# A change to a kernel

A Trainium2 kernel in raw Bass. Each change is traced through the code before it is run; then its result is given, and at the end why.

## The inputs

From the reference program:

~~~python
D_MODEL = 1024
BATCH = 1
SEQ = 128
DEPTH = 2
DEC_BATCH = 1
DEC_SEQ = 128
PAST_LEN = 128
GRID_W = 64
MIX_WIDTH = D_MODEL
HEAD_DIM = 64
ATT_WIDTH = MIX_WIDTH // 2
N_ATT_HEADS = ATT_WIDTH // HEAD_DIM
N_KV_HEADS = N_ATT_HEADS // 4
ML_WIDTH = MIX_WIDTH - ATT_WIDTH
N_ML_HEADS = 4
ML_HEAD_DIM = ML_WIDTH // N_ML_HEADS
MLSTM_CHUNK = 64
Q_BLOCK = 128
ROPE_BASE = 10000.0
N_EXPERTS = 16
N_EXPERT_GROUPS = 4
EXPERTS_PER_GROUP = N_EXPERTS // N_EXPERT_GROUPS
TOP_K = 2
D_EXPERT = 512
EPS = 1e-6
IN_WIDTHS = (ATT_WIDTH, N_KV_HEADS * HEAD_DIM, N_KV_HEADS * HEAD_DIM,
             ML_WIDTH, ML_WIDTH, ML_WIDTH, ML_WIDTH, 2 * N_ML_HEADS, 2 * N_ML_HEADS)
D_IN = sum(IN_WIDTHS)
kernel_name = 'hybrid_mlstm_gqa_grouped_moe_diffusion_step'
_drawn_inputs = setup_inputs
def setup_inputs(seed: int = 0) -> dict:
    key = jax.random.key(seed)
    ks = jax.random.split(key, 26)
    nrm = lambda k, shape, s=1.0: jax.random.normal(k, shape, jnp.float32) * s
    L = DEPTH
    return {
        'x_prompt': nrm(ks[0], (BATCH, SEQ, D_MODEL)),
        'x_sample': nrm(ks[1], (DEC_BATCH, DEC_SEQ, D_MODEL)),
        'c': nrm(ks[2], (DEC_BATCH, D_MODEL)),
        'cache_k': nrm(ks[3], (DEC_BATCH, L, PAST_LEN, N_KV_HEADS, HEAD_DIM)),
        'cache_v': nrm(ks[4], (DEC_BATCH, L, PAST_LEN, N_KV_HEADS, HEAD_DIM)),
        'state_C': nrm(ks[5], (DEC_BATCH, L, 2, N_ML_HEADS, ML_HEAD_DIM, ML_HEAD_DIM), 0.3),
        'state_n': nrm(ks[6], (DEC_BATCH, L, 2, N_ML_HEADS, ML_HEAD_DIM), 0.3),
        'state_m': nrm(ks[7], (DEC_BATCH, L, 2, N_ML_HEADS), 0.5),
        'c_ctx': nrm(ks[8], (D_MODEL,)),
        'w_mod': nrm(ks[9], (L, D_MODEL, 6 * D_MODEL), 0.5 * D_MODEL ** -0.5),
        'b_mod': nrm(ks[10], (L, 6 * D_MODEL), 0.02),
        'g_mix': 1.0 + nrm(ks[11], (L, D_MODEL), 0.1),
        'g_ffn': 1.0 + nrm(ks[12], (L, D_MODEL), 0.1),
        'w_in': nrm(ks[13], (L, D_MODEL, D_IN), D_MODEL ** -0.5),
        'b_igate': nrm(ks[14], (L, 2, N_ML_HEADS), 0.1),
        'b_fgate': jnp.linspace(3.0, 6.0, N_ML_HEADS, dtype=jnp.float32) + nrm(ks[15], (L, 2, N_ML_HEADS), 0.1),
        'g_q': 1.0 + nrm(ks[16], (L, HEAD_DIM), 0.1),
        'g_k': 1.0 + nrm(ks[17], (L, HEAD_DIM), 0.1),
        'g_mh': 1.0 + nrm(ks[18], (L, ML_WIDTH), 0.1),
        'w_out': nrm(ks[19], (L, MIX_WIDTH, D_MODEL), MIX_WIDTH ** -0.5),
        'w_router': nrm(ks[20], (D_MODEL, N_EXPERTS), D_MODEL ** -0.5),
        'b_router': nrm(ks[21], (N_EXPERTS,), 0.01),
        'w_e_gate': nrm(ks[22], (L, N_EXPERTS, D_MODEL, D_EXPERT), D_MODEL ** -0.5),
        'w_e_up': nrm(ks[23], (L, N_EXPERTS, D_MODEL, D_EXPERT), D_MODEL ** -0.5),
        'w_e_down': nrm(ks[24], (L, N_EXPERTS, D_EXPERT, D_MODEL), D_EXPERT ** -0.5),
    }
def setup_inputs(seed=0):
    import zlib
    import numpy as np
    out = dict(_drawn_inputs(seed))
    spreads = {}
    factors = {'g_q': 5.595, 'state_m': 2.681}
    for name, (base, spread) in spreads.items():
        noise = np.random.default_rng([zlib.crc32(name.encode()), seed]).standard_normal(out[name].shape)
        drawn = base * np.exp(spread * noise) if base else spread * noise
        out[name] = __import__('jax').numpy.asarray(drawn.astype(out[name].dtype))
    for name, factor in factors.items():
        out[name] = (out[name] * factor).astype(out[name].dtype)
    return out
~~~

## The kernel

This version passes the check below. Parts that the changes do not touch are left out, as marked.

~~~python
from collections import deque
from contextlib import ExitStack
import numpy as np
import concourse.bass as bass
from concourse import mybir
F32 = mybir.dt.float32
I32 = mybir.dt.int32
BF16 = mybir.dt.bfloat16
ALU = mybir.AluOpType
ACT = mybir.ActivationFunctionType
AX_X = mybir.AxisListType.X
P = 128
D = 1024
KD = D // P
DEPTH = 2
NB = 2
TOK = NB * P
GRID_W = 64
HD = 64
NQ = 8
NKV = 2
MH = 4
MD = 128
ML = MH * MD
E = 16
GROUPS = 4
F = 512
KF = F // P
EPS = 1e-6
ROPE_BASE = 10000.0
SLOTS = 32
PLACES = NB * SLOTS
PAIRS = E // 2
QUADS = E // 4
QW4 = 4 * SLOTS
MOD = 6 * D
MODC = MOD // P
QW = (NQ + NKV) * HD
# ... lines 39 to 47 left out
C_ID, C_KEEP, C_COS, C_SIN, C_IOTA, C_TIE, C_SELG, C_SELR, C_END = (
# ... lines 49 to 59 left out
    half = HD // 2
# ... lines 61 to 74 left out
SECTION_CHUNKS = {(l, s): (16 * s, 16) for l in range(DEPTH) for s in range(3)}
# ... lines 76 to 82 left out
def last_section(l):
    return later_sections(l)[-1]
# ... lines 85 to 87 left out
LATE = KD * P
# ... lines 89 to 93 left out
def bank_plan():
# ... lines 95 to 97 left out
    def put(key, bank, signalled=True):
        plan[key] = (bank, uses[bank], fulls[bank])
        uses[bank] += 1
        fulls[bank] += signalled
# ... lines 102 to 108 left out
    for l in range(DEPTH):
# ... lines 110 to 137 left out
        at = [0]
# ... lines 139 to 162 left out
            put((("logits", b), l), 4 + b)
# ... lines 164 to 175 stand in the diff
            if pair % 2 == 1 and pair < PAIRS - 1:
                for i in range(4):
                    put((("gather", pair // 2 + 1, i), l), i % 2)
# ... lines 179 to 188 stand in the diff
def weight_plan():
# ... lines 190 to 192 left out
    def put(key):
        slot = order.popleft()
        plan[key] = (slot, uses.get(slot, 0), last.get(slot))
        uses[slot] = uses.get(slot, 0) + 1
        last[slot] = key
        order.append(slot)
# ... lines 199 to 224 left out
def build(nc, t):
    banks, weights = bank_plan(), weight_plan()
    with ExitStack() as ctx:
        def sem(name):
            return ctx.enter_context(nc.semaphore(name))
        def sb(name, shape, dt=F32, where=ctx):
            return where.enter_context(nc.sbuf_tensor(name, shape, dt))
        ps = [ctx.enter_context(nc.psum_tensor(f"ps{i}", [P, 512], F32)) for i in range(8)]
        ring = sb("ring", [P, RING, KD * WB])
# ... lines 234 to 236 left out
        xT = sb("xT", [P, KD, TOK])
        cT = sb("cT", [P, KD * NB + 30])
        cols = sb("cols", [P, DEPTH, ROWS_L])
        modc = sb("modc", [P, 2, MODC, NB])
# ... lines 241 to 247 left out
        C0 = sb("C0", [P, 2 * MH, MD + 1])
# ... lines 249 to 261 left out
        zeros = sb("zeros", [P, 1], BF16)
        count_i = sb("count_i", [P, DEPTH], I32)
        hT = sb("hT", [P, KD, TOK])
        ident = cst[:, C_ID:C_ID + P]
# ... lines 266 to 292 left out
        on = qkr[:, :, 0:NQ * HD]
        inter_s = hT.ap().rearrange("p k t -> p (k t)")[:, MH * TOK:MH * TOK + 6 * (MD + 1)].rearrange("p (n d e) -> p n d e", n=3, d=2)
        with ExitStack() as experts:
# ... lines 296 to 299 left out
            ye = sb("ye", [P, NB, D], where=experts)
# ... lines 301 to 310 left out
        gpick = lists[:, 4:8, :].rearrange("p k t -> p (k t)").rearrange("p (q b c) -> p q b c", q=QUADS, b=NB)
        hidT = ex[:, :].rearrange("p (k c) -> p k c", k=KF)
        scat = lists[:, 4:8, :]
        early = ye[:, :, :].rearrange("p b d -> p (b d)")
        awr = early[:, 0:(KD * NB + 1) * E]
        lr = early[:, 512:512 + TOK]
# ... lines 317 to 326 stand in the diff
        conde = prob[:, 1280:1280 + NB * KD].rearrange("p (b k) -> p b k", b=NB)
        bank_full = [sem(f"bank_full{i}") for i in range(8)]
        bank_read = [sem(f"bank_read{i}") for i in range(8)]
        slot_landed = [sem(f"slot_landed{i}") for i in range(OVER + 1)]
        mod_read = sem("mod_read")
        dve_step, act_step = sem("dve_step"), sem("act_step")
        const_in, x_in, cond_in, rows_in, small_in = (sem(n) for n in (
            "const_in", "x_in", "cond_in", "rows_in", "small_in"))
        gate_in = sem("gate_in")
        layer_in, state_out = sem("layer_in"), sem("state_out")
# ... lines 337 to 347 stand in the diff
                "spill_turn", "spill_landed", "spill_pick", "spill_gathered", "spill_in", "spill_hidden", "spill_exp",
                "spill_silu", "spill_act", "spill_turned", "spill_cols", "spill_down", "spill_back"))
        y_out, kv_out, m0_clear, eps_set = sem("y_out"), sem("kv_out"), sem("m0_clear"), sem("eps_set")
        first_read, last_half = sem("first_read"), sem("last_half")
        front_in = [sem(f"{g}_front_in") for g in HALVED]
        sum_step, late_step = sem("sum_step"), sem("late_step")
        def full(eng, key):
            bank, _, n = banks[key]
            eng.wait_ge(bank_full[bank], n + 1)
            return ps[bank]
        def taken(eng, *keys):
            for key in keys:
                bank, n, _ = banks[key]
                eng.wait_ge(bank_read[bank], n + 1)
        def free(key):
            return bank_read[banks[key][0]]
        def mod_row(l, s):
            n = section_slots(l, s)
            return ring[:, weights["mod", l, s, n - 1][0], 0:n * P]
# ... lines 367 to 381 left out
        def slot_space(slot):
# ... lines 383 to 392 stand in the diff
            return slot_space(SPILL_SLOTS[k])
# ... lines 394 to 403 left out
        def _(sp):
# ... lines 405 to 415 left out
            def was_read(key):
                if key[0] == "mod":
                    _, ml, ms, i = key
# ... lines 419 to 421 left out
                    if ms == 1 and i < section_slots(ml, ms) - 1:
                        sp.wait_ge(sum_step, sum_steps(ml) + 2 * NB * (i + 1))
                    elif ms == 3 and i < section_slots(ml, ms) - 1:
                        pass
# ... lines 426 to 432 stand in the diff
                    expert_read(*key[1:])
                else:
                    full(sp, ((key[0], 1), key[1]))
            def load_section(l, s, *which):
                first, chunks = SECTION_CHUNKS[l, s]
# ... lines 438 to 471 left out
            for l in range(DEPTH):
# ... lines 473 to 509 left out
                with sp.If(largest(sp, l) > SLOTS):
# ... lines 511 to 514 left out
                    with sp.Fori(0, E) as e:
                        sp.wait_ge(spill_turn[l], SPILLS * e + 1)
                        for k, w in enumerate((w_gate, w_up, w_down)):
# ... lines 518 to 528 stand in the diff
            def begin(key):
                bank, n, _ = banks[key]
                if n > 0:
                    pe.wait_ge(bank_read[bank], n)
                return ps[bank]
            def done(key, ins):
                ins.then_inc(bank_full[banks[key][0]], 1)
# ... lines 536 to 543 left out
            def late_rows(l, s):
                bank = begin(("modrow", l, s)) if s == 3 else ps[banks["modrow", l, s][0]]
                pe.wait_ge(late_step, NB * KD * (l + (s == 3)))
                for b in range(NB):
                    for g in range(4):
                        mm = pe.matmul(bank[32 * g:32 * g + 32, 0:LATE // 4], latelone[:, 31 - b:63 - b],
                                       latesum[b][:, g * LATE // 4:(g + 1) * LATE // 4], start=(s == 3 and b == 0), stop=(b == NB - 1),
                                       skip_group_check=s != 3)
                if s == 3:
                    done(("modrow", l, s), mm)
            def rows_past_late(l, s, *ks):
# ... lines 555 to 557 left out
                if 0 in ks:
                    pe.matmul(bank[:, :], zeros[:, :].broadcast_to([P, P]), zeros[:, :].broadcast_to([P, 512]), start=True, stop=False,
                              skip_group_check=True)
# ... lines 561 to 599 left out
            def section_columns(l, s):
                taken(pe, ("modrow", l, s))
                bank = begin(("modcol", l, s))
                for j in range(section_slots(l, s)):
                    mm = pe.transpose(bank[:, j * P:(j + 1) * P], mod_row(l, s)[:, j * P:(j + 1) * P], ident)
                done(("modcol", l, s), mm)
# ... lines 606 to 632 left out
            def warm(key, n, width=512):
                begin(key)
                for _ in range(n):
                    pe.matmul(ps[banks[key][0]][:, 0:width], zeros[:, :].broadcast_to([P, P]), zeros[:, :].broadcast_to([P, width]), start=True, stop=True)
# ... lines 637 to 677 left out
            for l in range(DEPTH):
# ... lines 679 to 942 left out
                fill = last_section(l)
                for i in range(4):
# ... lines 945 to 958 left out
                    if i == 2 and l + 1 < DEPTH:
                        rows_past_late(*fill, *FILLER[0])
                pe.wait_ge(part_ready, l + 1)
# ... lines 962 to 967 stand in the diff
                pe.wait_ge(sdot_ready, l + 1)
# ... lines 969 to 972 left out
                for b in range(NB):
                    taken(pe, (("logits", b), l))
                    mm = pe.matmul(bank[:, b * E:(b + 1) * E], lr[:, b * P:(b + 1) * P], cst[:, C_SELR:C_SELR + E],
                                   start=False, stop=(b == NB - 1), skip_group_check=True)
                done(("router", l), mm)
# ... lines 978 to 984 stand in the diff
                    if b == 1:
                        pe.wait_ge(h_p, HP_STEPS * l + (4, 6)[half])
                    if i != 2:
                        pe.wait_ge(h_a, HA_STEPS * l + 8 + (4, 8, None, 10)[i])
                    turned_rows = bank[:, :].rearrange("p (k q) -> p q k", k=KD)
                    for k in range(4):
                        mm = pe.transpose(turned_rows[:, 16 * k:16 * k + 16, :], h2[:, 4 * half + k, b * P:(b + 1) * P],
                                          ident.rearrange("p (q k) -> p q k", k=KD))
                    done((("tok", i), l), mm)
# ... lines 994 to 1002 left out
# ... lines 1003 to 1011 stand in the diff
# ... lines 1012 to 1040 left out
                def down(p):
                    w = [landed(("expert", l, p, 4 + j)).rearrange("p (k n) -> p k n", k=KF) for j in range(2)]
                    taken(pe, (("turn", p), l))
                    for part in range(2 if p == PAIRS - 1 else 1):
# ... lines 1045 to 1047 left out
                        for half in range(2):
                            key = (("down", p, half), l)
# ... lines 1050 to 1056 stand in the diff
                            if ks[-1] == KF - 1:
                                done(key, mm)
                def sums(b, dj):
                    return ps[4 + 2 * b + dj // 4][:, (dj % 4) * P:(dj % 4 + 1) * P]
# ... lines 1061 to 1067 left out
                def scatter_pair(p, lo, hi):
                    for dj in range(lo, hi):
                        if dj % 4 == 0:
                            taken(pe, (("down", p, dj // 4), l))
                        for b in range(NB):
                            r = slice(PLACES * b, PLACES * b + PLACES)
                            mm = pe.matmul(sums(b, dj), ye[r, p % 2, dj * P:(dj + 1) * P], scat[r, p // 2, p % 2 * P:(p % 2 + 1) * P],
# ... lines 1075 to 1080 stand in the diff
                        bank = begin((("scat", q), l))
# ... lines 1082 to 1090 left out
                def clear_sums():
                    for i in range(4):
                        taken(pe, (("scat", i), l))
                        begin((("y", i), l))
                        pe.matmul(ps[4 + i][:, :], zeros[:, :].broadcast_to([P, P]), zeros[:, :].broadcast_to([P, 512]), start=True, stop=False,
                                  skip_group_check=True)
                limit = []
                def pair(p):
                    q = p // 2
# ... lines 1100 to 1107 stand in the diff
                        scatter_quad(q - 1, 0, 4)
# ... lines 1109 to 1122 stand in the diff
                taken(pe, *[(("tok", i), l) for i in range(4)])
# ... lines 1124 to 1130 left out
                def spill(e, c):
                    n = SPILLS * e + c + 1
                    pe.wait_ge(spill_pick[l], n)
                    for k in range(KD):
                        for b in range(NB):
# ... lines 1136 to 1142 stand in the diff
                    for u in range(2):
# ... lines 1144 to 1153 left out
                    pe.wait_ge(spill_cols[l], n)
# ... lines 1155 to 1183 stand in the diff
            act.preload_act_table_set("natural_log_exp_and_others")
            for l in range(DEPTH):
                act.dma_start(rowsin[0:MODC, l, :], t["b_mod"][l].rearrange("(k c) -> k c", c=P)).then_inc(rows_in, 16)
# ... lines 1187 to 1192 left out
            for r in range(4):
                b, half = r // 2, r % 2
# ... lines 1195 to 1231 left out
            for l in range(DEPTH):
# ... lines 1233 to 1369 left out
                for h in range(MH):
                    ins = act.activation(cat[:, MH + h, 0:P], bank[:, h * P:(h + 1) * P], ACT.Copy,
                                         scale=cols[:, l, A_GMH + h:A_GMH + h + 1])
# ... lines 1373 to 1399 left out
                def pick_out(q, *which):
                    for i in which:
                        key = (("gather", q, i), l)
                        bank = full(act, key)
                        act.activation(xe[:, 2 * i:2 * i + 2, :].rearrange("p k (e b s) -> p b (k e) s", e=4, b=NB),
                                       bank[:, :].rearrange("p (b n s) -> p b n s", b=NB, n=8), ACT.Copy).then_inc(free(key), 1)
                def pair(p):
                    q, a = p // 2, p % 2
# ... lines 1408 to 1418 stand in the diff
                    bank = full(act, key)
# ... lines 1420 to 1430 stand in the diff
                    if p == 1:
                        count = largest(act, l)
                with act.If(count > SLOTS):
# ... lines 1434 to 1452 stand in the diff
            dve.memset(ones[:, :], 1.0).then_inc(ones_set, 1)
            dve.memset(zeros[:, :], 0.0).then_inc(ones_set, 1)
# ... lines 1455 to 1469 left out
            def modulation_columns(l, s):
                key = ("modcol", l, s)
                bank = full(dve, key)
                first, chunks = SECTION_CHUNKS[l, s]
                parts = 2 if (l, s) == last_section(0) else 1
                n = section_slots(l, s) // parts
                for part in range(parts):
                    span = slice(first + part * chunks // parts, first + (part + 1) * chunks // parts)
                    ins = dve.tensor_tensor(modc[:, l % 2, span, :].rearrange("p (g j) b -> p g j b", g=4),
                                            bank[:, part * n * P:(part + 1) * n * P].rearrange("p (j g r) -> p g j r", j=n, g=4)[:, :, :, 0:NB],
                                            per_col(cols[:, l, span].rearrange("p (g j) -> p g j", g=4), NB), ALU.add)
                ins.then_inc(free(key), 1)
                taken(dve, key)
                if s in (0, 2):
                    which, scale, g = (0, KD, A_GMIX) if s == 0 else (1, 4 * KD, A_GFFN)
                    dve.scalar_tensor_tensor(amp[:, l % 2, which, :, :], modc[:, l % 2, scale:scale + KD, :], 1.0,
                                             per_col(cols[:, l, g:g + KD], NB), ALU.add, ALU.mult).then_inc(mod_ready, 1)
# ... lines 1487 to 1531 left out
            def residual(l, name, gate, which=range(4)):
                for i in which:
                    key = ((name, i), l)
                    bank = full(dve, key)
                    for j in range(2):
                        for b in range(NB):
                            x = xT[:, 2 * i + j, b * P:(b + 1) * P]
                            c = j * TOK + b * P
                            ins = dve.scalar_tensor_tensor(x, bank[:, c:c + P], modc[:, l % 2, gate * KD + 2 * i + j, b:b + 1],
# ... lines 1541 to 1547 stand in the diff
                        dj, c = 4 * (i % 2) + j, i // 2
                        x = xT[:, dj, c * P:(c + 1) * P]
                        ins = dve.scalar_tensor_tensor(x, bank[:, j * P:(j + 1) * P], modc[:, l % 2, 5 * KD + dj, c:c + 1], x,
                                                       ALU.mult, ALU.add)
                    ins.then_inc(free(key), 1)
            for l in range(DEPTH):
# ... lines 1554 to 1845 left out
                step(dve.tensor_tensor(r(R_W), r(R_E), r(R_MASK), ALU.mult))
# ... lines 1847 to 1853 stand in the diff
                dve.tensor_copy(count_i[:, l:l + 1], r(R_X, 8, 9)).then_inc(free(key), 1)
                def pair(p):
                    n = 3 * PAIRS * l
                    dve.wait_ge(silu_exp, p + (PAIRS * l + 1))
# ... lines 1858 to 1860 left out
                    dve.wait_ge(silu_step, 3 * p + (n + 2))
                    dve.tensor_tensor(ex[:, :], full(dve, (("gate", p), l))[:, :], ex[:, :], ALU.mult).then_inc(silu_step, 1)
                    dve.wait_ge(silu_step, 3 * p + (n + 3))
                    dve.sem_inc(free((("gate", p), l)), 1)
# ... lines 1865 to 1880 stand in the diff
                        count = largest(dve, l)
                def spill(e, c):
# ... lines 1883 to 1890 left out
                    dve.wait_ge(spill_silu[l], m + 1)
                    for b in range(NB):
                        one = rt[:, R_G, bass.ds(e + b * E, 1)].broadcast_to([P, SLOTS])
                        ins = dve.tensor_tensor(sgate[:, b, :], spick[:, b, :], one, ALU.mult)
# ... lines 1895 to 1901 stand in the diff
                    dve.wait_ge(spill_silu[l], m + 3)
                    dve.reciprocal(some, some).then_inc(spill_silu[l], 1)
                    dve.wait_ge(spill_silu[l], m + 4)
                    dve.tensor_tensor(some, ps[2][0:PLACES, :], some, ALU.mult).then_inc(spill_silu[l], 1)
                    dve.wait_ge(spill_silu[l], m + 5)
                    dve.tensor_tensor(hid[0:PLACES, :, :].rearrange("p k q -> p q k"), ps[3][0:PLACES, :].rearrange("p (q k) -> p q k", k=KF),
                                      some.rearrange("p (q k) -> p q k", k=KF), ALU.mult).then_inc(spill_act[l], 1)
# ... lines 1909 to 1928 stand in the diff
                pool.dma_start(C0[:, :, 0:MD], t["state_C"][0, l].rearrange("a h d e -> d (a h) e")).then_inc(layer_in, 16)
# ... lines 1930 to 1955 left out
            for l in range(DEPTH):
# ... lines 1957 to 1976 left out
                taken(pool, (("C", MH - 1), l))
# ... lines 1978 to 1983 stand in the diff
                for k in range(6):
                    pool.tensor_scalar(h2[:, k, P:2 * P], sq2[:, k, P:2 * P], amp[:, l % 2, 1, k, 1:2],
                                       modc[:, l % 2, 3 * KD + k, 1:2], ALU.mult, ALU.add).then_inc(h_p, 1)
# ... lines 1987 to 1994 left out
                for h in range(2):
                    one = pick[:, 1, :, :].rearrange("p (q h e) c -> p q h e c", h=2, e=2)[:, :, 1 - h]
                    g = rt[:, R_G, E:2 * E].rearrange("p (q h e) -> p q h e", h=2, e=2)[:, :, 1 - h]
                    ins = pool.tensor_tensor(gpick[:, :, 1, h * PLACES:(h + 1) * PLACES].rearrange("p q (e c) -> p q e c", e=2),
                                             one, per_col(g, SLOTS), ALU.mult)
                ins.then_inc(gpick_ready, 1)
# ... lines 2001 to 2009 stand in the diff
        "b_router", "w_e_gate", "w_e_up", "w_e_down"]
_OUTS = [("y_prompt", (1, P, D)), ("y_sample", (1, P, D)), ("new_cache_k", (1, DEPTH, P, NKV, HD)),
# ... lines 2012 to 2027 left out
~~~

## The check

Each version is built for the chip and then run in the instruction-level simulator with its race detector on. The run must end, and the outputs must be finite and agree with the reference within bounds. A version can fail by a data race, a semaphore race, a deadlock, NaN or inf, wrong values, a read of memory that it has not written, or a refusal by the build. The simulator fills memory that was never written with NaN and refuses most reads of bytes that still belong to an earlier tile. The race detector takes semaphore waits and drains, with what follows from them, as order. Queue order serves between TensorE's matmuls and transposes, except in the row-tile case below; on another engine it does not order a compute instruction's write after an earlier compute instruction's read, whatever the distance. It also counts as data races, when nothing orders them, two engines on one PSUM bank and 32-partition quadrant, reads included; two matmuls from different row tiles of one tiling mode into one bank and quadrant; and two Pool instructions in which different Q7 cores both read or both write the same 16 partitions, the cores being counted from each operand's start partition. A wait on an engine's compute instruction covers its earlier compute instructions. Most reads of SBUF or PSUM bytes last written under another tensor's name are refused, padding included.

## Change 1, to the kernel above

~~~diff
--- before.py
+++ after.py
@@ -164,12 +164,17 @@
         turn("router")
         for i in range(4):
             turn(("tok", i))
+        if l + 1 == DEPTH:
+            put((("y", 0), l), 4)
+            put((("y", 1), l), 5)
         put(("pos", l), 6)
-        put(("count", l), 5)
+        if l + 1 == DEPTH:
+            put(("gt2", l), 6)
+        put(("count", l), 5 + l)
         for i, bank in enumerate((0, 3, 1, 2)):
             put((("gather", 0, i), l), bank)
-        for i in range(4):
-            put((("scat", i), l), 4 + i)
+        for i in range(4 if l + 1 < DEPTH else 2):
+            put((("scat", i), l), 4 + i + 2 * l)
         for pair in range(PAIRS):
             put((("gate", pair), l), 1)
             put((("up", pair), l), 2)
@@ -179,10 +184,8 @@
             put((("turn", pair), l), 3)
             put((("down", pair, 0), l), 3)
             put((("down", pair, 1), l), 2)
-        for i in range(4):
+        for i in range(4) if l + 1 < DEPTH else (2, 3):
             put((("y", i), l), 4 + i)
-    for r in range(4):
-        put(("out", r), r)
     return plan
 PROJ = {"mk": (1280, 512), "mq": (768, 512), "mv": (1792, 512), "aq": (0, 512), "akv": (512, 256),
         "mo": (2304, 512)}
@@ -317,10 +320,10 @@
         cmpa = early[:, 768:768 + P].rearrange("p (n i j) -> p n i j", i=4, j=4)
         late = lists[:, 0:4, :].rearrange("p k t -> p (k t)")
         spick, sgate = (late[:, c:c + PLACES].rearrange("p (b c) -> p b c", b=NB) for c in (0, PLACES))
-        sscat = late[0:PLACES, 128:128 + P]
+        sscat = late[:, 128:128 + P]
         shid = late[:, 384:384 + KF * PLACES].rearrange("p (k c) -> p k c", k=KF)
         xtok = ring[:, RING - 1, 0:NB * D].rearrange("p (b d) -> p b d", b=NB)
-        gated = hT[:, :, 0:P]
+        gt2 = C0[:, :, :].rearrange("p g e -> p (g e)")[:, 0:D]
         otok = sq2[:, :, :].rearrange("p k t -> p (k t)").rearrange("p (b d) -> p b d", b=NB)
         rowsin = prob[0:ROWS_L, 0:DEPTH * P].rearrange("p (l c) -> p l c", l=DEPTH)
         condr = prob[:, 1024:1024 + NB * KD].rearrange("p (b k) -> p b k", b=NB)
@@ -337,11 +340,11 @@
         names = ("ones_set cond_exp cond_silu mod_ready square_a square_v xr_ready h_a h_v h_p gate_plus awr_ready sdot_ready log1p scan_diff scan_exp "
                  "decay_exp decay_ready qk_sq qk_ssq qk_rstd qk_ready score_max kw_ready "
                  "head_rstd ml_ready head_sum part_ready c0_ready logit_max logit_exp mask_ready pick_ready gates_ready "
-                 "gpick_ready silu_exp silu_step gated_ready").split()
+                 "gpick_ready silu_exp silu_step gt2_bias").split()
         (ones_set, cond_exp, cond_silu, mod_ready, square_a, square_v, xr_ready, h_a, h_v, h_p, gate_plus, awr_ready, sdot_ready, log1p, scan_diff, scan_exp,
          decay_exp, decay_ready, qk_sq, qk_ssq, qk_rstd, qk_ready, score_max, kw_ready,
          head_rstd, ml_ready, head_sum, part_ready, c0_ready, logit_max, logit_exp, mask_ready, pick_ready, gates_ready,
-         gpick_ready, silu_exp, silu_step, gated_ready) = (sem(n) for n in names)
+         gpick_ready, silu_exp, silu_step, gt2_bias) = (sem(n) for n in names)
         (spill_turn, spill_landed, spill_pick, spill_gathered, spill_in, spill_hidden, spill_exp, spill_silu,
          spill_act, spill_turned, spill_cols, spill_down, spill_back) = (
             [sem(f"{n}{l}") for l in range(DEPTH)] for n in (
@@ -383,10 +386,13 @@
             if slot < RING:
                 return ring[:, slot, :]
             return over[:, :] if slot == OVER else beside[:, slot - RING, :]
-        def turned(p):
-            return p % 2 if p < PAIRS - 2 else 0
-        def out_rows(p):
-            if p < PAIRS - 2:
+        def turned(l, p):
+            return p % 2 if l + 1 < DEPTH and p < PAIRS - 2 else 0
+        def spilled(l, b):
+            first = (SLOTS if l + 1 < DEPTH else PLACES) * b
+            return slice(first, first + SLOTS)
+        def out_rows(l, p):
+            if l + 1 < DEPTH and p < PAIRS - 2:
                 return (slice(0, 64), p % 2), (slice(64, P), 1 - p % 2)
             return ((slice(0, P), p % 2),)
         def spill_weights(k):
@@ -426,7 +432,7 @@
                     elif i < section_slots(ml, ms) - 1:
                         sp.wait_ge(mod_read, section_reads(ml, ms, i + 1))
                     else:
-                        full(sp, ("modcol", ml, ms))
+                        full(sp, ("gt2", ml) if ms == 3 else ("modcol", ml, ms))
                 elif key[0] == "out":
                     full(sp, (("mix", 2 * key[2] + 1), key[1]))
                 elif key[0] == "expert":
@@ -518,11 +524,10 @@
                             sp.dma_start(spill_weights(k).rearrange("p (k n) -> p k n", k=(KD, KD, KF)[k]),
                                          w[l, e]).then_inc(spill_landed[l], 16)
                     sp.wait_ge(spill_turn[l], SPILLS * E + 1)
-            for b, name in enumerate(("y_prompt", "y_sample")):
-                for half in range(2):
-                    taken(sp, ("out", 2 * b + half))
-                    c = slice(half * 512, half * 512 + 512)
-                    sp.dma_start(t[name][0][:, c], otok[:, b, c]).then_inc(y_out, 16)
+            for b, half in ((0, 0), (1, 0), (1, 1)):
+                taken(sp, (("y", 2 * b + half), DEPTH - 1))
+                c = slice(half * 512, half * 512 + 512)
+                sp.dma_start(t[("y_prompt", "y_sample")[b]][0][:, c], otok[:, b, c]).then_inc(y_out, 16)
             sp.wait_ge(y_out, 16 * 2 * NB)
         @block.tensor
         def _(pe):
@@ -962,6 +967,25 @@
                 norm_sums(("ssq2", l), sq2, squares_before(l, 1), (0,), True, False)
                 raw_logits(l, 3)
                 norm_sums(("ssq2", l), sq2, squares_before(l, 1), (6, 7), False, True)
+                def own_rows(b):
+                    for half in range(2):
+                        bank = begin((("y", 2 * b + half), l))
+                        pe.matmul(bank[:, :], zeros[:, :].broadcast_to([P, P]), zeros[:, :].broadcast_to([P, 512]), start=True, stop=False,
+                                  skip_group_check=True)
+                        for k in range(4):
+                            pe.matmul(bank[:, k * P:(k + 1) * P], xT[:, 4 * half + k, b * P:(b + 1) * P], ident, start=False, stop=False,
+                                      skip_group_check=True)
+                def gate_over_places():
+                    taken(pe, ("modrow", l, 3))
+                    for half, key in enumerate((("modcol", l, 3), ("gt2", l))):
+                        bank = begin(key)
+                        for g in range(2 * half, 2 * half + 2):
+                            c = (g - 2 * half) * LATE // 4
+                            for b in range(NB):
+                                mm = pe.matmul(bank[PLACES * b:PLACES * b + PLACES, c:c + LATE // 4],
+                                               ident[:, 32 * g + b:32 * g + b + 1].broadcast_to([P, PLACES]),
+                                               mod_row(l, 3)[:, 0:LATE // 4], start=True, stop=True)
+                        done(key, mm)
                 bank = begin(("router", l))
                 pe.matmul(bank[:, 0:2 * E], zeros[:, :].broadcast_to([P, P]), zeros[:, :].broadcast_to([P, 2 * E]), start=True, stop=False,
                           skip_group_check=True)
@@ -978,7 +1002,7 @@
                 if l + 1 < DEPTH:
                     rows_past_late(*fill, *FILLER[1])
                 else:
-                    warm((("tok", 0), l), 9)
+                    own_rows(0)
                 def token_rows(i):
                     b, half = i // 2, i % 2
                     bank = begin((("tok", i), l))
@@ -1003,9 +1027,13 @@
                 pe.matmul(bank[:, 0:E], keep[:, 0, :], m[0], start=True, stop=True)
                 done(("pos", l), pe.matmul(bank[:, E:2 * E], keep[:, 0, :], m[1], start=True, stop=True))
                 token_rows(2)
-                section_columns(*fill)
-                token_rows(3)
-                warm((("scat", 0), l), 3)
+                if l + 1 < DEPTH:
+                    section_columns(*fill)
+                    token_rows(3)
+                    warm((("scat", 0), l), 3)
+                else:
+                    token_rows(3)
+                    gate_over_places()
                 def gather(q, *which):
                     for i in which:
                         bank = begin((("gather", q, i), l))
@@ -1050,7 +1078,7 @@
                             bank = begin(key) if part == 0 else ps[banks[key][0]]
                             for k in ks:
                                 for g in range(4):
-                                    j, b = g % 2, (g // 2 + turned(p)) % 2
+                                    j, b = g % 2, (g // 2 + turned(l, p)) % 2
                                     c = j * PLACES + b * SLOTS
                                     mm = pe.matmul(bank[32 * g:32 * g + 32, :], hidT[:, k, c:c + SLOTS],
                                                    w[j][:, k, half * 512:(half + 1) * 512], start=(k == 0), stop=(k == KF - 1))
@@ -1075,6 +1103,25 @@
                                            start=False, stop=False, skip_group_check=True)
                             if p == PAIRS - 1 and dj % 4 == 3:
                                 done((("y", 2 * b + dj // 4), l), mm)
+                def scatter_rows(p, half):
+                    taken(pe, (("down", p, half), l))
+                    for b in range(NB):
+                        r = slice(PLACES * b, PLACES * b + PLACES)
+                        mm = pe.matmul(ps[4 + 2 * b + half][:, :], scat[r, p // 2, p % 2 * P:(p % 2 + 1) * P],
+                                       ye[r, p % 2, half * 512:(half + 1) * 512], start=False, stop=False, skip_group_check=True)
+                        if p == PAIRS - 1:
+                            done((("y", 2 * b + half), l), mm)
+                def scatter_maps_by_pair():
+                    pe.wait_ge(gpick_ready, l + 1)
+                    for i in range(2):
+                        bank = begin((("scat", i), l))
+                        for q in (2 * i, 2 * i + 1):
+                            for j in range(2):
+                                for b in range(NB):
+                                    c, at = (j + b) % 2 * PLACES, (q - 2 * i) * TOK + j * P
+                                    mm = pe.matmul(bank[PLACES * b:PLACES * b + PLACES, at:at + P],
+                                                   gpick[:, q, b, c:c + PLACES], ident, start=True, stop=True)
+                        done((("scat", i), l), mm)
                 def scatter_maps():
                     pe.wait_ge(gpick_ready, l + 1)
                     for q in range(QUADS):
@@ -1100,8 +1147,12 @@
                     refill = p % 2 == 1 and q + 1 < QUADS
                     into_hidden(p, 0)
                     into_hidden(p, 1)
-                    if p == 0:
+                    if p == 0 and l + 1 == DEPTH:
+                        scatter_maps_by_pair()
+                    elif p == 0:
                         scatter_maps()
+                    elif l + 1 == DEPTH:
+                        scatter_rows(p - 1, 0)
                     elif p == PAIRS - 1:
                         scatter_pair(p - 1, 0, 4)
                     elif p % 2 == 0:
@@ -1109,14 +1160,19 @@
                     if refill:
                         gather(q + 1, 0, 1)
                     turn_hidden(p)
-                    if p == PAIRS - 1:
+                    if p > 0 and l + 1 == DEPTH:
+                        scatter_rows(p - 1, 1)
+                    elif p == PAIRS - 1:
                         scatter_pair(p - 1, 4, KD)
                     elif p % 2 == 0 and p > 0:
                         scatter_quad(q - 1, 4, KD)
                     if refill:
                         gather(q + 1, 2, 3)
                     if p == 0:
-                        clear_sums()
+                        if l + 1 < DEPTH:
+                            clear_sums()
+                        else:
+                            own_rows(1)
                         limit.append(largest(pe, l))
                     down(p)
                 pe.wait_ge(pick_ready, 2 * l + 1)
@@ -1136,7 +1192,7 @@
                             at = k * PLACES + b * SLOTS
                             pe.matmul(ps[0][:, at:at + SLOTS], htok[:, b, k, :], spick[:, b, :], start=True, stop=True)
                     for b in range(NB):
-                        mm = pe.matmul(ps[1][SLOTS * b:SLOTS * b + SLOTS, 0:P], sgate[:, b, :], ident, start=True, stop=True)
+                        mm = pe.matmul(ps[1][spilled(l, b), 0:P], sgate[:, b, :], ident, start=True, stop=True)
                     mm.then_inc(spill_gathered[l], 1)
                     pe.wait_ge(spill_in[l], n)
                     pe.wait_ge(spill_landed[l], 48 * e + 48)
@@ -1155,29 +1211,34 @@
                     w = spill_weights(2).rearrange("p (k n) -> p k n", k=KF)
                     for half in range(2):
                         for k in range(KF):
-                            mm = pe.matmul(ps[half][0:PLACES, :], shid[:, k, :], w[:, k, half * 512:(half + 1) * 512],
-                                           start=(k == 0), stop=(k == KF - 1))
+                            for b in range(NB):
+                                mm = pe.matmul(ps[half][spilled(l, b), :], shid[:, k, SLOTS * b:SLOTS * b + SLOTS],
+                                               w[:, k, half * 512:(half + 1) * 512], start=(k == 0), stop=(k == KF - 1))
                     mm.then_inc(spill_down[l], 1)
                     pe.wait_ge(spill_back[l], n)
-                    for dj in range(KD):
-                        for b in range(NB):
-                            r = slice(SLOTS * b, SLOTS * b + SLOTS)
-                            mm = pe.matmul(sums(b, dj), ye[r, 0, dj * P:(dj + 1) * P], sscat[r, :],
-                                           start=False, stop=False, skip_group_check=True)
+                    if l + 1 < DEPTH:
+                        for dj in range(KD):
+                            for b in range(NB):
+                                r = spilled(l, b)
+                                mm = pe.matmul(sums(b, dj), ye[r, 0, dj * P:(dj + 1) * P], sscat[r, :],
+                                               start=False, stop=False, skip_group_check=True)
+                    else:
+                        for half in range(2):
+                            for b in range(NB):
+                                r = spilled(l, b)
+                                mm = pe.matmul(ps[4 + 2 * b + half][:, :], sscat[r, :], ye[r, 0, half * 512:(half + 1) * 512],
+                                               start=False, stop=False, skip_group_check=True)
                     mm.then_inc(spill_turn[l], 1)
                 with pe.If(limit[0] > SLOTS):
                     taken(pe, (("down", PAIRS - 1, 0), l), (("down", PAIRS - 1, 1), l))
                     with pe.Fori(0, E) as e:
                         with pe.Fori(0, SPILLS) as c:
                             spill(e, c)
-                scatter_pair(PAIRS - 1, 0, KD)
-            for r in range(4):
-                b, half = r // 2, r % 2
-                taken(pe, (("y", 2 * b + half), DEPTH - 1))
-                bank = begin(("out", r))
-                for k in range(4):
-                    mm = pe.transpose(bank[:, k * P:(k + 1) * P], xT[:, 4 * half + k, b * P:(b + 1) * P], ident)
-                done(("out", r), mm)
+                if l + 1 < DEPTH:
+                    scatter_pair(PAIRS - 1, 0, KD)
+                else:
+                    scatter_rows(PAIRS - 1, 0)
+                    scatter_rows(PAIRS - 1, 1)
         @block.scalar
         def _(act):
             note, settle, step = stepper(act, act_step)
@@ -1408,11 +1469,15 @@
                     refill = a == 1 and q + 1 < QUADS
                     bank = full(act, (("gate", p), l))
                     act.activation(ex[:, :], bank[:, :], ACT.Exp, scale=-1.0).then_inc(silu_exp, 1)
-                    if p == 0:
+                    if p == 0 and l + 1 < DEPTH:
                         for i in (0, 2):
                             key = (("scat", i), l)
                             bank = full(act, key)
                             act.activation(scat[:, i, :], bank[:, 0:TOK], ACT.Copy).then_inc(free(key), 1)
+                    elif p == 0:
+                        key = (("scat", 0), l)
+                        bank = full(act, key)
+                        act.activation(scat[:, 0:2, :], bank[:, :].rearrange("p (q c) -> p q c", q=2), ACT.Copy).then_inc(free(key), 1)
                     if refill:
                         pick_out(q + 1, 0, 1)
                     key = (("turn", p), l)
@@ -1420,11 +1485,12 @@
                     act.activation(ex[:, :], bank[:, :], ACT.Copy).then_inc(free(key), 1)
                     if refill:
                         pick_out(q + 1, 2, 3)
-                    key = (("down", p, 0), l)
-                    bank = full(act, key)
-                    for r, plane in out_rows(p):
-                        ins = act.activation(ye[r, plane, 0:512], bank[r, :], ACT.Copy)
-                    ins.then_inc(free(key), 1)
+                    if l + 1 < DEPTH:
+                        key = (("down", p, 0), l)
+                        bank = full(act, key)
+                        for r, plane in out_rows(l, p):
+                            ins = act.activation(ye[r, plane, 0:512], bank[r, :], ACT.Copy)
+                        ins.then_inc(free(key), 1)
                 pick_out(0, 0, 1, 2, 3)
                 for p in range(PAIRS):
                     pair(p)
@@ -1434,19 +1500,13 @@
                     with act.Fori(1, SPILLS * E + 1) as n:
                         act.wait_ge(spill_hidden[l], n)
                         act.activation(ex[0:PLACES, :], ps[2][0:PLACES, :], ACT.Exp, scale=-1.0).then_inc(spill_exp[l], 1)
-            taken(act, ("modcol", *last_section(DEPTH - 1)))
             for half in range(2):
-                key = (("y", 2 + half), DEPTH - 1)
+                c = slice(half * 512, half * 512 + 512)
+                key = (("y", half), DEPTH - 1)
                 bank = full(act, key)
-                for j in range(4):
-                    dj = 4 * half + j
-                    ins = act.activation(gated[:, dj, :], bank[:, j * P:(j + 1) * P], ACT.Copy,
-                                         scale=modc[:, (DEPTH - 1) % 2, 5 * KD + dj, 1:2])
-                ins.then_inc(gated_ready, 1)
-            for r in (0, 1, 3):
-                c = slice(r % 2 * 512, r % 2 * 512 + 512)
-                bank = full(act, ("out", r))
-                act.activation(otok[:, r // 2, c], bank[:, :], ACT.Copy).then_inc(free(("out", r)), 1)
+                act.activation(otok[:, 0, c], bank[:, :], ACT.Copy).then_inc(free(key), 1)
+            taken(act, (("y", 1), DEPTH - 1))
+            act.dma_start(t["y_prompt"][0][:, 512:1024], otok[:, 0, 512:1024]).then_inc(y_out, 16)
         @block.vector
         def _(dve):
             note, settle, step = stepper(dve, dve_step)
@@ -1541,7 +1601,7 @@
                                                            x, ALU.mult, ALU.add)
                     ins.then_inc(free(key), 1)
             def add_experts(l):
-                for i in range(4) if l + 1 < DEPTH else (0, 1):
+                for i in range(4):
                     key = (("y", i), l)
                     bank = full(dve, key)
                     for j in range(4):
@@ -1847,7 +1907,14 @@
                 step(dve.tensor_reduce(r(R_X, 6, 8), beb(R_W), AX_X, ALU.add))
                 step(dve.reciprocal(r(R_X, 6, 8), r(R_X, 6, 8)))
                 dve.tensor_tensor(beb(R_G), beb(R_W), per_col(r(R_X, 6, 8), E), ALU.mult).then_inc(gates_ready, 1)
-                modulation_columns(*last_section(l))
+                if l + 1 < DEPTH:
+                    modulation_columns(*last_section(l))
+                else:
+                    dve.wait_ge(gt2_bias, 16)
+                    for half, key in enumerate((("modcol", l, 3), ("gt2", l))):
+                        c = slice(half * 512, half * 512 + 512)
+                        dve.tensor_tensor(gt2[:, c], full(dve, key)[:, :], gt2[:, c], ALU.add).then_inc(free(key), 1)
+                    taken(dve, ("modcol", l, 3), ("gt2", l))
                 key = ("count", l)
                 bank = full(dve, key)
                 step(dve.tensor_reduce(r(R_X, 8, 9), bank[:, 0:2 * E], AX_X, ALU.max))
@@ -1865,16 +1932,26 @@
                     key = (("up", p), l)
                     bank = full(dve, key)
                     dve.tensor_tensor(hid[:, :, :].rearrange("p k q -> p (k q)"), bank[:, :], ex[:, :], ALU.mult).then_inc(free(key), 1)
-                    if p == 0:
+                    if p == 0 and l + 1 < DEPTH:
                         for i in (1, 3):
                             key = (("scat", i), l)
                             bank = full(dve, key)
                             dve.tensor_copy(scat[:, i, :], bank[:, 0:TOK]).then_inc(free(key), 1)
-                    key = (("down", p, 1), l)
-                    bank = full(dve, key)
-                    for r, plane in out_rows(p):
-                        ins = dve.tensor_copy(ye[r, plane, 512:1024], bank[r, :])
-                    ins.then_inc(free(key), 1)
+                    elif p == 0:
+                        key = (("scat", 1), l)
+                        bank = full(dve, key)
+                        dve.tensor_copy(scat[:, 2:4, :], bank[:, :].rearrange("p (q c) -> p q c", q=2)).then_inc(free(key), 1)
+                    if l + 1 < DEPTH:
+                        key = (("down", p, 1), l)
+                        bank = full(dve, key)
+                        for r, plane in out_rows(l, p):
+                            ins = dve.tensor_copy(ye[r, plane, 512:1024], bank[r, :])
+                        ins.then_inc(free(key), 1)
+                    else:
+                        for half in range(2):
+                            key, c = (("down", p, half), l), slice(half * 512, half * 512 + 512)
+                            bank = full(dve, key)
+                            dve.tensor_tensor(ye[:, p % 2, c], bank[:, :], gt2[:, c], ALU.mult).then_inc(free(key), 1)
                 for p in range(PAIRS):
                     pair(p)
                     if p == 1:
@@ -1895,7 +1972,9 @@
                     ins.then_inc(spill_pick[l], 1)
                     dve.wait_ge(spill_gathered[l], n)
                     dve.tensor_copy(xe[:, 0:2, :].rearrange("p k c -> p (k c)"), ps[0][:, :]).then_inc(spill_silu[l], 1)
-                    dve.tensor_copy(sscat, ps[1][0:PLACES, 0:P]).then_inc(spill_in[l], 1)
+                    for b in range(NB):
+                        ins = dve.tensor_copy(sscat[spilled(l, b), :], ps[1][spilled(l, b), 0:P])
+                    ins.then_inc(spill_in[l], 1)
                     some = ex[0:PLACES, :]
                     dve.wait_ge(spill_exp[l], n)
                     dve.tensor_scalar(some, some, 1.0, None, ALU.add).then_inc(spill_silu[l], 1)
@@ -1909,20 +1988,27 @@
                     dve.wait_ge(spill_turned[l], n)
                     dve.tensor_copy(shid[:, :, :].rearrange("p k c -> p (k c)"), ps[1][:, 0:KF * PLACES]).then_inc(spill_cols[l], 1)
                     dve.wait_ge(spill_down[l], n)
-                    dve.tensor_copy(ye[0:PLACES, 0, 0:512], ps[0][0:PLACES, :]).then_inc(spill_silu[l], 1)
-                    dve.tensor_copy(ye[0:PLACES, 0, 512:1024], ps[1][0:PLACES, :]).then_inc(spill_back[l], 1)
+                    for half, moved in enumerate((spill_silu[l], spill_back[l])):
+                        c = slice(half * 512, half * 512 + 512)
+                        for b in range(NB):
+                            r = spilled(l, b)
+                            if l + 1 < DEPTH:
+                                ins = dve.tensor_copy(ye[r, 0, c], ps[half][r, :])
+                            else:
+                                ins = dve.tensor_tensor(ye[r, 0, c], ps[half][r, :], gt2[r, c], ALU.mult)
+                        ins.then_inc(moved, 1)
                 with dve.If(count > SLOTS):
                     dve.sem_inc(spill_turn[l], 1)
                     with dve.Fori(0, E) as e:
                         with dve.Fori(0, SPILLS) as c:
                             spill(e, c)
                     dve.wait_ge(spill_turn[l], SPILLS * E + 1)
-                add_experts(l)
-            dve.wait_ge(gated_ready, 2)
-            x = xT[:, 4:8, P:2 * P]
-            dve.tensor_tensor(x, x, gated[:, 4:8, :], ALU.add).then_inc(free((("y", 3), DEPTH - 1)), 1)
-            bank = full(dve, ("out", 2))
-            dve.tensor_copy(otok[:, 1, 0:512], bank[:, :]).then_inc(free(("out", 2)), 1)
+                if l + 1 < DEPTH:
+                    add_experts(l)
+            for half in range(2):
+                key, c = (("y", 2 + half), DEPTH - 1), slice(half * 512, half * 512 + 512)
+                bank = full(dve, key)
+                dve.tensor_copy(otok[:, 1, c], bank[:, :]).then_inc(free(key), 1)
         @block.gpsimd
         def _(pool):
             def layer_loads(l):
@@ -1978,6 +2064,8 @@
                 pool.dma_start(t["new_state_C"][0, l].rearrange("a h d e -> d (a h) e"), Cn[:, :, 0:MD]).then_inc(state_out, 16)
                 taken(pool, ("nT", l))
                 pool.dma_start(t["new_state_n"][0, l].rearrange("a h c -> (a h) c"), nst[:, :]).then_inc(state_out, 16)
+                if l + 1 == DEPTH:
+                    pool.dma_start(gt2, t["b_mod"][l, 5 * D:6 * D].partition_broadcast(P)).then_inc(gt2_bias, 16)
                 pool.wait_ge(state_out, 16 * STATE_OUTS * (l + 1))
                 pool.wait_ge(mod_ready, 2 * l + 3)
                 pool.wait_ge(xr_ready, XR_STEPS * l + 6)
@@ -2001,9 +2089,6 @@
                 if l + 1 < DEPTH:
                     full(pool, (("y", 3), l))
                     layer_loads(l + 1)
-            pool.wait_ge(gated_ready, 1)
-            x = xT[:, 0:4, P:2 * P]
-            pool.tensor_tensor(x, x, gated[:, 0:4, :], ALU.add).then_inc(free((("y", 2), DEPTH - 1)), 1)
             pool.wait_ge(kv_out, 32 * DEPTH)
 _INS = ["x_prompt", "x_sample", "c", "cache_k", "cache_v", "state_C", "state_n", "state_m", "c_ctx", "w_mod",
         "b_mod", "g_mix", "g_ffn", "w_in", "b_igate", "b_fgate", "g_q", "g_k", "g_mh", "w_out", "w_router",
~~~

### Trace

1. Hunks in order.
- Bank plan: in layer 1, y0 and y1 go to banks 4 and 5 before pos; gt2 to 6; count to 6; two scat keys to 6 and 7; y2 and y3 last. The out keys go.
- Views: sscat spans all partitions; `gated` goes; gt2 is 1024 columns of C0. Semaphore gated_ready becomes gt2_bias.
- `turned`, `spilled`, `out_rows` take the layer.
- SP: ring release for section 3 waits on gt2; three y stores remain.
- PE: own_rows, gate_over_places, scatter_rows, scatter_maps_by_pair, spill rows, ending.
- ACT: one scat copy, no down copy in layer 1, y0/y1 copies, one y DMA.
- DVE: gt2 sums, scat copy, gated down, spill, y2/y3 copies.
- Pool: bias DMA into gt2; the final add goes.

2. Banks 4 and 5 in layer 1. `own_rows(0)` runs `begin((("y", 0), l))` after the router loop, whose `taken(pe, (("logits", b), l))` has met both logits reads, and logits sit in `4 + b`. No later layer-1 key is put there: count is `5 + l` = 6 and scat is `4 + i + 2 * l` = 6, 7. Could a tok key be in bank 4? Tok keys are put before y0 while PE begins y0 first, so that would hang. The list that `turn` cycles over is left out; no printed line puts a tok there.

3. Bank 6 in layer 1, from pos on: pos, gt2, count, scat0, y2. PE issues pos, then gate_over_places (gt2), then what follows `def gather`, with count among the omitted lines, then scat0 at p = 0, then y2 in `own_rows(1)`. Readers give one increment each: gt2 by the DVE add, count by `count_i`, scat0 by ACT, y2 by DVE. Is there a cycle? PE's gt2 waits for the pos read. The printed DVE code after the gates goes straight to the gt2 add, count and pairs, so a DVE pos read lies earlier. DVE's add waits for PE's gt2 and the bias DMA; count then waits for the add. The chain has no loop.

4. Bank 7 and modcol. modcol for (1,3) is put in omitted lines. Its PE place moved from before token_rows(3) to after it. That matters only if it shares a bank with tok 3 or pos, which the printed lines do not show.

5. Arithmetic of gate_over_places. LATE // 4 = 256. For half 0, g = 0, 1 gives c = 0, 256; half 1, g = 2, 3 likewise. The stationary is ident column 32g + b repeated 64 times, so rows 64b to 64b+63 receive mod_row row 32g + b. late_rows writes group g at rows 32g, with batch b in row 32g + b through the one in `latelone[:, 31 - b:63 - b]`, and all 32 rows of each group are written, so no NaN is multiplied by zero. Old modulation_columns read chunk g * n + j, with n = 2, so group g covers columns 256g to 256g+255: the same order. Each matmul has start=True; the Trainium skill's PSUM page says that this clears bits and keeps data, and nothing accumulates across columns. Values close.

6. The ring slot of mod_row. SP formerly waited for modcol; modcol's done now covers only g = 0, 1, while g = 2, 3 read the row until gt2's done. The line `full(sp, ("gt2", ml) if ms == 3 else ...)` covers the last reader, and gt2 needs no expert weight, so the later release blocks nothing it depends on.

7. gt2 lives in C0: 8 x 129 = 1032 columns, of which 1024 are used. Does the Pool DMA overwrite C0 while it is read? It follows `taken(pool, (("C", MH - 1), l))` and `taken(pool, ("nT", l))`. These cover PE's C and nT matmuls, what PE issued before them, and what the reader of each bank did earlier. Lines reading C0 elsewhere are left out; the stores printed beside it read Cn and nst. The DMA raises gt2_bias by 16, and DVE waits for 16 before `tensor_tensor(gt2[:, c], ..., gt2[:, c], ALU.add)`: one PSUM input, legal. The closing `taken(dve, ("modcol", l, 3), ("gt2", l))` makes the sums complete before the pairs read them.

8. Scatter maps. gpick for batch 1 stores half 1 - h in block h, so pair j sits in block 1 - j; `c = (j + b) % 2 * PLACES` gives 64 for j=0, b=1 and 0 for j=1, b=1. Right. Output lands in rows 64b, columns (q - 2i) * 256 + 128j. The copy to `scat[:, 0:2, :]` puts quad q in plane q, and scatter_rows reads `scat[r, p // 2, p % 2 * P...]`: p = 0 reads plane 0 first half, p = 3 plane 1 second half, p = 7 plane 3 second half. scat overlays gpick plane for plane; full(scat0) follows the reads of planes 0, 1 and full(scat1) those of 2, 3. The overwrite is ordered.

9. Down rows. With turned = 0, g = 0..3 give (j,b) = (0,0), (1,0), (0,1), (1,1), so rows 64b hold experts j in order, matching scat's block order. DVE multiplies whole rows by gt2, whose rows 64b are batch b, and writes ye plane p % 2. At p = 2 plane 0 is rewritten: PE issued scatter_rows(0, ·) in pair 1, before down(2), and DVE waits for full(down 2). At p = 7 the scatter runs after the loop, and `taken(pe, down)` guards it. Removed ACT copies leave no wait: both down frees come from DVE.

10. Accumulation in 4 to 7. own_rows starts with a zero matmul, then adds x as xT.T @ ident; 4 * half + k covers chunks 0 to 7. For batch 1 begin waits for both scat copies, which also orders scat writes before scatter_rows(0, 0) in pair 1. Row tiles: batch 0 uses rows 0, batch 1 rows 64, in different banks, so two row tiles of one mode never share a bank. No later start=True touches these banks. xT is final: the squares and logits that PE already waited for follow the mix residual.

11. Spill, layer 1: `spilled` gives rows 0–31 and 64–95. sgate.T, the down matmuls, gt2[r, c], sscat[r] and ye[r, 0] all use these rows, so operands share a start partition. `late[:, 128:256]` stays below shid at 384. The last iteration's spill_turn still closes it. spill_silu and spill_back are raised once each as before; pair 7 sits in plane 1, untouched.

12. Ending. done for y0..y3 at p = 7 comes after each bank's last matmul. ACT copies banks 4, 5, DVE 6, 7, each behind `full` on its y key, which PE raises at p = 7; otok overlays sq2. Four DMAs give 64 on y_out, and SP waits for 64. ACT's own DMA follows `taken(act, (("y", 1), ...))`. gated_ready has no remaining waiter, and modc's gate-5 columns of layer 1 have no printed reader.

13. Weighing. No printed line shows a fault. The riskiest new access is the bias DMA over C0, closed as far as shown by the waits on C and nT; next are the unseen banks of tok and modcol, which could only hang. The forecast is a pass.

Verdict before the run: it passes the check (chance of passing: 75 in 100).

### Result

The version passed the check. It also gave the right result on a Trainium2 chip.

## Why change 1 passed

A near version failed with a data race:

~~~text
RaceCondition: Single-core race (core 0)
WRITE(ring) without proper synchronization with prior op READ(ring) which is PE instruction #1989, but this WRITE is only synchronized with PE instructions through #1985. The current op is SDMA packets on HWDGE queue of SP (qSPDynamicHW) engines 0,1,2,3,4,5,6,7,8,9,10,11,12,13,14,15 (#107 on engine 0).
Prior Instruction I-3141 :  PE Matmult out=[dt.float32@ps6_set+33024:[[512, 64], [1, 256]]] in=[dt.float32@ring_set+8192:[[28672, 128], [1, 256]], dt.float32@cst_set+97:[[800, 128], [0, 64]]] start_tensor_calc=True stop_tensor_calc=True tile_size=(128, 64) tile_position=(0, 64)  update:S[bank_full6]++1
[cut]
~~~

From that version to this one:

~~~diff
--- before.py
+++ after.py
@@ -433,5 +433,5 @@
                         sp.wait_ge(mod_read, section_reads(ml, ms, i + 1))
                     else:
-                        full(sp, ("modcol", ml, ms))
+                        full(sp, ("gt2", ml) if ms == 3 else ("modcol", ml, ms))
                 elif key[0] == "out":
                     full(sp, (("mix", 2 * key[2] + 1), key[1]))
~~~

The most fragile place is the release of the ring slot that holds `mod_row(l, 3)`. In layer 1, `gate_over_places` reads that slot in two rounds. Groups g = 0, 1 end in `done` for `("modcol", l, 3)`. Groups g = 2, 3 read the same `mod_row(l, 3)[:, 0:LATE // 4]` and end in `done` for `("gt2", l)`. SP may refill the slot only after the second round, and `full(sp, ("gt2", ml) if ms == 3 else ("modcol", ml, ms))` waits for exactly that.

The near version waited on `("modcol", ml, ms)`. Its message names the gap: the ring write was ordered only through PE #1985, while PE #1989 still read the ring. The printed matmul fits the last of the second round: `cst_set+97` is 32 * 3 + 1, so g = 3, b = 1; the output offset 33024 is 64 * 512 + 256, so row 64, column 256; and it updates bank_full6, gt2's bank. Four matmuls per key put modcol's `done` at #1985 and gt2's at #1989.

The deciding rule is the check's: a semaphore wait on a compute instruction covers that instruction and the engine's earlier compute instructions, not later ones. In the kernel before the change, `section_columns` made all its reads of `mod_row(l, s)` before its single `done`, so modcol sufficed there.

The trace in hindsight. The forecast was right. Step 6 decided it: it saw that modcol's `done` covers only g = 0, 1 and closed the later reads on the gt2 wait, the very line the near version lacks. Steps 2, 3, 4 and 7 rested partly on left-out lines: the bank of tok, the place of count and the pos read, the bank of modcol, and the other readers of C0. The passing run shows that none of these causes a hang or a race in the simulator on this input.

To carry over. When one engine's last reads of a buffer are split over two completion signals, check that the wait which lets a DMA refill the buffer covers the later signal, since a wait on one compute instruction does not cover that engine's later ones.
